# A change to a kernel

A Trainium2 kernel in Tile for eight cores. Each change is traced through the code before it is run; then its result is given, and at the end why.

## The inputs

From the reference program:

~~~python
D_MODEL = 1024
BATCH = 1
SEQ = 1024
DEPTH = 1
D_MIX = 2 * D_MODEL
SSD_WIDTH = D_MIX // 2
SSD_HEAD_DIM = 64
SSD_HEADS = SSD_WIDTH // SSD_HEAD_DIM
SSD_GROUPS = 2
SSD_HPG = SSD_HEADS // SSD_GROUPS
SSD_STATE = 128
CONV_WIDTH = 4
RET_WIDTH = D_MIX - SSD_WIDTH
RET_HEADS = 8
RET_V_DIM = RET_WIDTH // RET_HEADS
RET_QK_DIM = RET_V_DIM // 2
CHUNK = 128
D_FF = -(-8 * D_MODEL // (3 * 256)) * 256
ROPE_BASE = 10000.0
EPS = 1e-6
DT_MIN = 0.001
DT_MAX = 0.1
BC_WIDTH = SSD_GROUPS * SSD_STATE
CONV_CH = SSD_WIDTH + 2 * BC_WIDTH
QK_WIDTH = RET_HEADS * RET_QK_DIM
PROJ_SIZES = [SSD_WIDTH, CONV_CH, SSD_HEADS, QK_WIDTH, QK_WIDTH, RET_WIDTH, RET_WIDTH]
PROJ_SPLITS = [int(s) for s in np.cumsum(PROJ_SIZES)[:-1]]
D_PROJ = sum(PROJ_SIZES)
kernel_name = "hybrid_ssd_retention_parallel_heads"
_first_inputs = setup_float32
_narrow_inputs = setup_float32
~~~

The reference program's inputs, by name, type and shape, before any split over the cores:

~~~text
x: bfloat16 [1, 1024, 1024]
norm1_w: bfloat16 [1, 1024]
w_in: bfloat16 [1, 1024, 5648]
conv_w: bfloat16 [1, 4, 1536]
conv_b: bfloat16 [1, 1536]
dt_bias: bfloat16 [1, 16]
a_log: bfloat16 [1, 16]
d_skip: bfloat16 [1, 16]
ssd_norm_w: bfloat16 [1, 1024]
ret_norm_w: bfloat16 [1, 1024]
w_out: bfloat16 [1, 2048, 1024]
norm2_w: bfloat16 [1, 1024]
w_gate: bfloat16 [1, 1024, 2816]
w_up: bfloat16 [1, 1024, 2816]
w_down: bfloat16 [1, 2816, 1024]
final_norm_w: bfloat16 [1024]
~~~

## The kernel

This version passes the check below.

~~~python
import math
import numpy as np
import ml_dtypes
import concourse.bass as bass
import concourse.tile as tile
from concourse import mybir
from concourse.kernels.custom_comms.mesh import (
    tile_mesh_allgather_device,
    tile_mesh_alltoall_device,
)
from concourse.libnrt import (
    PhysicalAddress,
    get_dma_mask_from_physical,
    logical_to_physical_core_id,
)
from contextlib import ExitStack
BF = mybir.dt.bfloat16
F32 = mybir.dt.float32
ACT = mybir.ActivationFunctionType
ALU = mybir.AluOpType
GROUPS = [list(range(8))]
D = 1024
S = 1024
FF = 2816
EPS = 1e-6
NPRE = 5
def input_shard_spec():
    return {}
def _bf(a):
    return np.ascontiguousarray(np.asarray(a, dtype=np.float32).astype(ml_dtypes.bfloat16))
def _constants():
    f = np.float32
    c = {}
    c["ident"] = _bf(np.eye(128))
    perm = np.zeros((128, 128), f)
    for b in (0, 64):
        for m in range(32):
            perm[b + m + 32, b + m] = -1.0
            perm[b + m, b + m + 32] = 1.0
    c["perm"] = _bf(perm)
    half = 32
    inv = (10000.0 ** (-np.arange(half, dtype=np.float64) / half))
    ang = np.arange(S, dtype=np.float64)[None, :] * inv[:, None]
    cos = np.tile(np.cos(ang), (4, 1))
    sin = np.tile(np.sin(ang), (4, 1))
    cos[64:] *= 0.125
    sin[64:] *= 0.125
    c["cos"] = _bf(cos)
    c["sin"] = _bf(sin)
    lg = np.log1p(-np.exp2(-5.0 - np.arange(8, dtype=np.float64)))
    pos = np.arange(128, dtype=np.float64)
    diff = pos[None, :] - pos[:, None]
    mask = np.where(diff[None] >= 0, np.exp(np.maximum(diff, 0)[None] * lg[:, None, None]), 0.0)
    qd = np.exp((pos + 1)[None, :] * lg[:, None])
    qdb = np.broadcast_to(qd[:, None, :], (8, 128, 128))
    c["rethead"] = _bf(np.concatenate([mask, qdb], axis=2).reshape(1024, 256))
    kd = np.exp((127 - pos)[None, :] * lg[:, None])
    cd = np.broadcast_to(np.exp(128 * lg)[:, None], (8, 128))
    c["retsc"] = np.ascontiguousarray(np.stack([kd, cd], axis=2).astype(f).reshape(1024, 2))
    c["tri"] = np.where(diff >= 0, 1.0, 0.0).astype(f)
    sel = np.zeros((96, 32), f)
    for r in range(96):
        if r % 32 < 16:
            sel[r, r % 32] = 1.0
            sel[r, 16 + r % 32] = -1.0
    c["sel"] = _bf(sel)
    return c
def kernel(tc, ins, outs):
    nc = tc.nc
    pid = nc.partition_id()
    cst = {k: nc.inline_tensor(v, name="c_" + k) for k, v in _constants().items()}
    x_d = ins["x"][0]
    win = ins["w_in"][0].rearrange("(k p) n -> p k n", p=128)
    blk = pid // 2
    half = pid % 2
    grp = pid // 4
    es = ExitStack()
    with es:
        es.enter_context(nc.allow_non_contiguous_dma(reason="params"))
        wp = es.enter_context(tc.tile_pool(name="wp", bufs=1))
        fp = es.enter_context(tc.tile_pool(name="ffw", bufs=NPRE))
        ps = es.enter_context(tc.tile_pool(name="ps", bufs=6, space=bass.MemoryType.PSUM))
        pt = es.enter_context(tc.tile_pool(name="pt", bufs=2, space=bass.MemoryType.PSUM))
        sb = es.enter_context(tc.tile_pool(name="sb", bufs=1))
        rot = es.enter_context(tc.tile_pool(name="rot", bufs=2))
        es.enter_context(tc.manual_schedule())
        def T(shape, dt, name, tag=None):
            return sb.tile(shape, dt, name=name, tag=tag or name)
        def pst(name="p"):
            return ps.tile([128, 512], F32, name=name, tag="p")
        def ptt(name="t"):
            return pt.tile([128, 1024], BF, name=name, tag="t")
        def warm(n):
            p = pt.tile([128, 512], F32, name="warm", tag="t")
            for i in range(n):
                nc.tensor.matmul(p[:], ones[:], ones[:].unsqueeze(1).broadcast_to([128, 4, 128]), start=True, stop=True)
        def load_w(eng, w, off, n, o=0):
            eng.dma_start(w[:, :, o : o + n], win[:, :, bass.ds(off, n)])
        def table(eng, name, shape, dt, src):
            t = T(shape, dt, name)
            eng.dma_start(t[:], src)
            return t
        def col(name):
            return ins[name].rearrange("a c -> c a")
        def lane(name):
            return ins[name][0].rearrange("(k p) -> p k", p=128)
        hTh = [T([128, 9, 2, 128], BF, f"hT{i}") for i in range(4)]
        cc1 = ExitStack()
        cc = cc1.enter_context(tc.collective(replica_groups=GROUPS, shared_outs=[t[:] for t in hTh], sems=4))
        mhalf = T([128, 1], F32, "mhalf")
        nc.gpsimd.memset(mhalf[:], -0.5)
        wbc = T([128, 8, 128], BF, "wbc")
        wx = T([128, 8, 128], BF, "wx")
        wv = T([128, 8, 130], BF, "wv")
        wqk = T([128, 8, 128], BF, "wqk")
        wz = T([128, 8, 128], BF, "wz")
        wg_ = T([128, 8, 128], BF, "wgr")
        xo = table(nc.sync, "xo", [128, D], BF, x_d[bass.ds(pid * 128, 128), :])
        n1 = table(nc.sync, "n1", [128, 8], BF, lane("norm1_w"))
        ident = table(nc.sync, "ident", [128, 128], BF, cst["ident"][:, :])
        load_w(nc.sync, wbc, blk * 128 + 2048, 128)
        load_w(nc.sync, wv, pid * 128 + 3600, 128)
        cw = T([128, 2, 4], BF, "cw")
        cb = T([128, 2], BF, "cb")
        cwd = ins["conv_w"][0].rearrange("k c -> c k")
        for i, off, eng in ((1, blk * 128 + 1024, nc.gpsimd), (0, pid * 128, nc.sync)):
            eng.dma_start(cw[:, i, :], cwd[bass.ds(off, 128), :])
            eng.dma_start(cb[:, i : i + 1], col("conv_b")[bass.ds(off, 128), :])
        def gate(t):
            nc.vector.memset(t, 0.0)
        nc.scalar.preload_act_table_set("silu_and_others")
        epst = T([128, 1], F32, "epst")
        nc.vector.memset(epst[:], EPS)
        ones = T([128, 128], BF, "ones")
        nc.vector.memset(ones[:], 1.0)
        onesf = T([128, 128], F32, "onesf")
        nc.vector.memset(onesf[:], 1.0)
        for i in range(4):
            nc.vector.memset(hTh[i][:, 0, :, 125:128], 0.0)
        def rms_pow(ss):
            ms = rot.tile([128, 1], F32, name="ms")
            nc.vector.tensor_scalar(ms[:], ss[:, 0:1], ss[:, 1:2], EPS, op0=ALU.add, op1=ALU.add)
            r = rot.tile([128, 1], F32, name="r")
            nc.gpsimd.tensor_tensor(r[:], ms[:], mhalf[:], op=ALU.pow)
            return r
        def sq_act(src, ss):
            junk = rot.tile([128, 512], BF, name="junk")
            nc.scalar.activation(junk[:, 0 : src.shape[-1]], src, ACT.Square, scale=1.0 / 32, accum_out=ss)
        def sq_dve(src, ss):
            junk = rot.tile([128, 512], BF, name="junk2", tag="ta")
            nc.vector.scalar_tensor_tensor(junk[:], src, 1.0 / D, src, op0=ALU.mult, op1=ALU.mult, accum_out=ss)
        warm(11)
        ss = rot.tile([128, 2], F32, name="ss")
        sq_act(xo[:, 0:512], ss[:, 0:1])
        sq_dve(xo[:, 512:1024], ss[:, 1:2])
        r = rms_pow(ss)
        xn = T([128, D], BF, "xn", "L")
        nc.vector.tensor_scalar(xn[:, 0:512], xo[:, 0:512], r[:], None, op0=ALU.mult)
        nc.vector.tensor_scalar(xn[:, 512:1024], xo[:, 512:1024], r[:], None, op0=ALU.mult)
        hown = [T([128, 4, 128], BF, f"hown{i}") for i in range(2)]
        waits = []
        for i in range(4):
            p = ptt()
            for k in range(2):
                ch = i * 2 + k
                nc.tensor.transpose(p[:, k * 128 : (k + 1) * 128], xn[:, ch * 128 : (ch + 1) * 128], ident[:])
            if i == 1:
                gate(wv[0:1, 0, 128:129])
                load_w(nc.sync, wv, pid * 2 + 2560, 2, 128)
            k0 = (i % 2) * 2
            own = hown[i // 2][:, k0 : k0 + 2, :]
            nc.vector.tensor_tensor(
                own,
                p[:, 0:256].rearrange("p (k t) -> p k t", k=2),
                n1[:, i * 2 : i * 2 + 2].unsqueeze(2).broadcast_to([128, 2, 128]),
                op=ALU.mult,
            )
            dst = hTh[i][:, 1:9]
            inc = cc.remote_dma_broadcast_einops(
                dst.rearrange("p r k t -> p r (k t)"),
                own.rearrange("p k t -> p (k t)"),
                remote_sem=cc.sems[i],
                repeat="R p f -> S p R f",
            )
            waits.append((cc.sems[i], inc, hTh[i][:]))
        for sem, inc, dst in waits:
            cc.wait_inc(sem, inc, acquire=[dst])
        cc1.close()
        warm(10)
        cwf = T([128, 2, 4], F32, "cwf")
        nc.vector.tensor_copy(cwf[:], cw[:])
        cbf = T([128, 2], F32, "cbf")
        nc.vector.tensor_copy(cbf[:], cb[:])
        dg = T([128, 2, 4, 128], BF, "dg")
        for i in (1, 0):
            for k in range(4):
                nc.vector.tensor_scalar(dg[:, i, k, :], ident[:], cwf[:, i, k : k + 1], None, op0=ALU.mult)
        vm = T([128, 8], F32, "vm")
        nc.vector.tensor_reduce(vm[:], wv[:, :, 0:128], axis=mybir.AxisListType.X, op=ALU.add)
        nc.vector.tensor_scalar(vm[:], vm[:], 1.0 / 128, None, op0=ALU.mult)
        for k in range(8):
            nc.vector.tensor_scalar(wv[:, k, 0:128], wv[:, k, 0:128], vm[:, k : k + 1], None, op0=ALU.subtract)
        gate(wqk[0:1, 0, 0:1])
        load_w(nc.sync, wqk, pid * 64 + 2576, 64)
        load_w(nc.sync, wqk, pid * 64 + 3088, 64, 64)
        dtb = table(nc.sync, "dtb", [128, 2], BF, ins["dt_bias"][0:1, bass.ds(pid * 2, 2)].broadcast_to([128, 2]))
        alog = table(nc.sync, "alog", [128, 2], BF, ins["a_log"][0:1, bass.ds(pid * 2, 2)].broadcast_to([128, 2]))
        dsk = T([128, 1], BF, "dsk")
        for h in range(2):
            nc.sync.dma_start(
                dsk[h * 64 : (h + 1) * 64, :], col("d_skip")[bass.ds(pid * 2 + h, 1), :].broadcast_to([64, 1])
            )
        perm = table(nc.sync, "perm", [128, 128], BF, cst["perm"][:, :])
        cosT = table(nc.sync, "cosT", [128, S], BF, cst["cos"][:, :])
        sinT = table(nc.sync, "sinT", [128, S], BF, cst["sin"][:, :])
        tri = table(nc.sync, "tri", [128, 128], F32, cst["tri"][:, :])
        sel = table(nc.sync, "sel", [96, 32], BF, cst["sel"][:, :])
        rh = table(nc.sync, "rh", [128, 256], BF, cst["rethead"][bass.ds(pid * 128, 128), :])
        rs = table(nc.sync, "rs", [128, 2], F32, cst["retsc"][bass.ds(pid * 128, 128), :])
        load_w(nc.sync, wx, pid * 128 + 1024, 128)
        def htok(k, lo, n):
            return hTh[k // 2][:, 1 + lo : 1 + lo + n, k % 2, :]
        def proj(w, hf):
            p = pst()
            for k in range(8):
                nc.tensor.matmul(p[:], w[:, k, :], htok(k, hf * 4, 4), start=(k == 0), stop=(k == 7))
            return p
        ubc = T([128, 3 + 512], BF, "ubc")
        v = T([128, 8, 128], BF, "v")
        dtr = T([128, 8, 2], F32, "dtr")
        pm = pst()
        ph = pst()
        pvs = [pst() for c in range(4)]
        for kk in (range(0, 2), range(2, 4), range(4, 6), range(6, 8)):
            for k in kk:
                nc.tensor.matmul(
                    pm[:], wbc[:, k, :], hTh[k // 2][:, bass.ds(half * 4 + 1, 4), k % 2, :], start=(k == 0), stop=(k == 7)
                )
            for k in kk:
                nc.tensor.matmul(
                    ph[:, 0:3], wbc[:, k, :], hTh[k // 2][:, bass.ds(half * 4, 1), k % 2, 125:128], start=(k == 0), stop=(k == 7)
                )
            for c in range(4):
                for k in kk:
                    nc.tensor.matmul(pvs[c][:, 0:130], htok(k, c, 1), wv[:, k, :], start=(k == 0), stop=(k == 7))
        nc.vector.tensor_copy(ubc[:, 3:], pm[:])
        nc.vector.tensor_copy(ubc[:, 0:3], ph[:, 0:3])
        for c in range(4):
            nc.scalar.copy(v[:, c, :], pvs[c][:, 0:128])
            nc.vector.tensor_copy(dtr[:, c, :], pvs[c][:, 128:130])
        def vproj(c):
            p = pst()
            for j in range(2):
                for k in range(8):
                    nc.tensor.matmul(
                        p[:, j * 130 : (j + 1) * 130], htok(k, c + j, 1), wv[:, k, :], start=(k == 0), stop=(k == 7)
                    )
            pv = p[:, 0:260].rearrange("p (j n) -> p j n", j=2)
            nc.scalar.copy(v[:, c : c + 2, :], pv[:, :, 0:128])
            nc.vector.tensor_copy(dtr[:, c : c + 2, :], pv[:, :, 128:130])
        bco = T([128, 512], BF, "bco")
        p = pst()
        for k in range(4):
            nc.tensor.matmul(p[:], dg[:, 1, k, :], ubc[:, k : k + 512], start=(k == 0), stop=(k == 3))
        nc.scalar.activation(bco[:], p[:], ACT.Silu, bias=cbf[:, 1:2])
        ebc = T([128, 8, 512], BF, "ebc")
        tile_mesh_allgather_device(tc, ebc[:], bco[:], "R p f -> S p R f", replica_groups=GROUPS)
        vproj(4)
        vproj(6)
        gate(wz[0:1, 0, 0:1])
        load_w(nc.sync, wz, pid * 128, 128)
        load_w(nc.sync, wg_, pid * 128 + 4624, 128)
        rnw = table(nc.sync, "rnw", [128, 1], BF, col("ret_norm_w")[bass.ds(pid * 128, 128), :])
        snw = table(nc.sync, "snw", [128, 8], BF, lane("ssd_norm_w"))
        n2 = table(nc.sync, "n2", [128, 8], BF, lane("norm2_w"))
        fnw = table(nc.sync, "fnw", [128, D], BF, ins["final_norm_w"][:].unsqueeze(0).broadcast_to([128, D]))
        wo = wp.tile([128, 16, D], BF, name="wo")
        wod = ins["w_out"][0].rearrange("(k p) n -> p k n", p=128)
        wgd = ins["w_gate"][0].rearrange("(k p) n -> p k n", p=128)
        wud = ins["w_up"][0].rearrange("(k p) n -> p k n", p=128)
        wdd = ins["w_down"][0].rearrange("(k p) n -> p k n", p=128)
        fw = {}
        def ffn_loads(g, tags=None):
            if tags:
                fg = T([128, 8, 256], BF, f"fg{g}", tags[0])[:]
                fu = T([128, 8, 256], BF, f"fu{g}", tags[1])[:]
                fd = T([128, 2, D], BF, f"fd{g}", tags[2])[:]
            else:
                fg = fp.tile([128, 8, 256], BF, name="fg")[:]
                fu = fp.tile([128, 8, 256], BF, name="fu")[:]
                fd = fp.tile([128, 2, D], BF, name="fd")[:]
            fw[g] = (fg, fu, fd)
            return [
                (fg, wgd[:, :, g * 256 : (g + 1) * 256]),
                (fu, wud[:, :, g * 256 : (g + 1) * 256]),
                (fd, wdd[:, 2 * g : 2 * g + 2, :]),
            ]
        pending = [(wo[:, k : k + 4, :], wod[:, k : k + 4, :]) for k in (0, 4, 8, 12)]
        for g in range(NPRE):
            pending += ffn_loads(g)
        def release(n):
            todo = pending[:n]
            del pending[:n]
            if todo:
                gate(todo[0][0][0:1, 0, 0:1])
            for dst, src in todo:
                nc.sync.dma_start(dst, src)
        nc.vector.tensor_tensor(dtr[:], dtr[:], dtb[:].unsqueeze(1).broadcast_to([128, 8, 2]), op=ALU.add)
        nc.scalar.preload_act_table_set("natural_log_exp_and_others")
        aneg = T([128, 2], F32, "aneg")
        nc.scalar.activation(aneg[:], alog[:], ACT.Exp)
        ab = T([128, 8, 2], F32, "ab")
        nc.scalar.activation(ab[:], dtr[:], ACT.Abs)
        nc.scalar.activation(ab[:], ab[:], ACT.Exp, scale=-1.0)
        nc.scalar.activation(ab[:], ab[:], ACT.Ln, bias=1.0)
        qk = T([128, S], BF, "qk")
        ux = T([128, 3 + S], BF, "ux")
        cX = T([128, S], BF, "cX")
        qT = T([64, S], BF, "qT")
        kT = T([64, S], BF, "kT")
        qd = T([64, S], BF, "qd")
        nc.vector.memset(ux[:, 0:3], 0.0)
        tst = T([96, 128], BF, "tst")
        nc.vector.memset(tst[:], 0.0)
        dskf = T([128, 1], F32, "dskf")
        nc.vector.tensor_copy(dskf[:], dsk[:])
        dgd = T([128, 128], BF, "dgd")
        nc.vector.tensor_scalar(dgd[:], ident[:], dskf[:], None, op0=ALU.mult)
        rnwf = T([128, 1], F32, "rnwf")
        nc.vector.tensor_copy(rnwf[:], rnw[:])
        p = proj(wqk, 0)
        nc.scalar.copy(qk[:, 0:512], p[:])
        dt = T([128, 8, 2], F32, "dt")
        nc.vector.scalar_tensor_tensor(dt[:], dtr[:], 0.0, ab[:], op0=ALU.max, op1=ALU.add)
        dta = T([128, 16], F32, "dta")
        nc.vector.scalar_tensor_tensor(
            dta[:].rearrange("p (c h) -> p c h", h=2),
            dt[:],
            -1.0,
            aneg[:].unsqueeze(1).broadcast_to([128, 8, 2]),
            op0=ALU.mult,
            op1=ALU.mult,
        )
        p1 = pst()
        for k in range(4):
            nc.tensor.matmul(p1[:], wqk[:, k, :], htok(k, 4, 4), start=(k == 0), stop=False)
        pd = pst()
        nc.tensor.matmul(pd[0:16, 128:256], dta[:], tri[:], start=True, stop=True)
        nc.tensor.matmul(pd[:, 0:16], tri[:], dta[:], start=True, stop=True)
        nc.tensor.matmul(pd[:, 16:32], onesf[:], dta[:], start=True, stop=True)
        for k in range(4, 8):
            nc.tensor.matmul(p1[:], wqk[:, k, :], htok(k, 4, 4), start=False, stop=(k == 7))
        nc.scalar.copy(qk[:, 512:1024], p1[:])
        prot = [pst()]
        nc.tensor.matmul(prot[0][:], perm[:], qk[:, 0:512], start=True, stop=True)
        def rotary(hf):
            sl = slice(hf * 512, (hf + 1) * 512)
            ta = rot.tile([128, 512], BF, name="ta")
            tb = rot.tile([128, 512], BF, name="tb")
            nc.vector.tensor_tensor(tb[:], qk[:, sl], cosT[:, sl], op=ALU.mult)
            yield
            nc.vector.tensor_tensor(ta[:], prot[hf][:], sinT[:, sl], op=ALU.mult)
            yield
            nc.vector.tensor_tensor(qT[:, sl], ta[0:64, :], tb[0:64, :], op=ALU.add)
            yield
            nc.vector.tensor_tensor(kT[:, sl], ta[64:128, :], tb[64:128, :], op=ALU.add)
            nc.gpsimd.tensor_tensor(
                qd[:, sl].rearrange("p (c l) -> p c l", c=4),
                qT[:, sl].rearrange("p (c l) -> p c l", c=4),
                rh[0:64, 128:256].unsqueeze(1).broadcast_to([64, 4, 128]),
                op=ALU.mult,
            )
            yield
        r0 = rotary(0)
        acT = T([16, 128], F32, "acT")
        nc.vector.tensor_copy(acT[:], pd[0:16, 128:256])
        acs = T([128, 32], F32, "acs")
        nc.vector.tensor_copy(acs[:], pd[:, 0:32])
        for i in range(3):
            tb16 = T([16, 128], BF, f"tb16{i}")
            nc.vector.tensor_copy(tb16[:], acT[:])
            next(r0)
            nc.vector.tensor_copy(tst[32 * i : 32 * i + 16, :], tb16[:])
            if i < 2:
                acT2 = T([16, 128], F32, f"acT{i}")
                nc.vector.tensor_tensor(acT2[:], acT[:], tb16[:], op=ALU.subtract)
                acT = acT2
        next(r0)
        release(1)
        dece = T([128, 16], F32, "dece")
        nc.vector.tensor_tensor(dece[:], acs[:, 16:32], acs[:, 0:16], op=ALU.subtract)
        nc.scalar.activation(dece[:], dece[:], ACT.Exp)
        cdec = T([128, 16], F32, "cdec")
        nc.scalar.activation(cdec[:], acs[:, 16:32], ACT.Exp)
        p = proj(wx, 0)
        nc.scalar.copy(ux[:, 3:515], p[:])
        prot.append(pst())
        nc.tensor.matmul(prot[1][:], perm[:], qk[:, 512:1024], start=True, stop=True)
        for _ in rotary(1):
            pass
        release(2)
        p = proj(wx, 1)
        nc.scalar.copy(ux[:, 515:1027], p[:])
        cB = T([128, S], BF, "cB")
        cC = T([128, S], BF, "cC")
        nc.gpsimd.tensor_copy(cB[:].rearrange("p (r f) -> p r f", r=2), ebc[:, bass.ds(grp * 2, 2), :])
        nc.gpsimd.tensor_copy(cC[:].rearrange("p (r f) -> p r f", r=2), ebc[:, bass.ds(grp * 2 + 4, 2), :])
        L = T([128, 16, 128], BF, "L")
        E = T([128, 16, 128], BF, "E")
        def decay(g):
            p = pst()
            for j in range(4):
                ch = g * 4 + j
                nc.tensor.matmul(
                    p[:, j * 128 : (j + 1) * 128],
                    sel[:, ch : ch + 1].broadcast_to([96, 128]),
                    tst[:],
                    start=True,
                    stop=True,
                )
            pv = p[:].rearrange("p (c l) -> p c l", c=4)
            nc.scalar.activation(E[:, g * 4 : g * 4 + 4, :], pv, ACT.Exp)
            lp = rot.tile([128, 4, 128], F32, name="lp", tag="rstd")
            for j in range(4):
                ch = g * 4 + j
                nc.vector.tensor_scalar(
                    lp[:, j, :], pv[:, j, :], acs[:, ch : ch + 1], 0.0, op0=ALU.subtract, op1=ALU.min
                )
            nc.scalar.activation(L[:, g * 4 : g * 4 + 4, :], lp[:], ACT.Exp)
        decay(0)
        decay(1)
        scT = T([128, 8, 128], BF, "scT")
        for hf in range(2):
            p = pst()
            for j in range(4):
                cs = slice((hf * 4 + j) * 128, (hf * 4 + j + 1) * 128)
                nc.tensor.matmul(p[:, j * 128 : (j + 1) * 128], kT[:, cs], qT[:, cs], start=True, stop=True)
            nc.vector.tensor_tensor(
                scT[:, hf * 4 : hf * 4 + 4, :],
                p[:].rearrange("p (c l) -> p c l", c=4),
                rh[:, 0:128].unsqueeze(1).broadcast_to([128, 4, 128]),
                op=ALU.mult,
            )
        release(2)
        snwf = T([128, 8], F32, "snwf")
        nc.vector.tensor_copy(snwf[:], snw[:])
        def wo_scale(k):
            nc.gpsimd.tensor_scalar(wo[:, k, :], wo[:, k, :], snwf[:, k : k + 1], None, op0=ALU.mult)
        kt = T([128, 8, 64], BF, "ktok")
        p = ptt()
        for c in range(8):
            nc.tensor.transpose(p[:, c * 64 : (c + 1) * 64], kT[:, c * 128 : (c + 1) * 128], ident[0:64, 0:64])
        nc.scalar.mul(kt[:].rearrange("p c d -> p (c d)"), p[:, 0:512], rs[:, 0:1])
        decay(2)
        decay(3)
        Bt = T([128, 8, 128], BF, "Bt", "wv")
        p = ptt()
        for c in range(8):
            nc.tensor.transpose(p[:, c * 128 : (c + 1) * 128], cB[:, c * 128 : (c + 1) * 128], ident[:])
        nc.scalar.copy(Bt[:].rearrange("p c n -> p (c n)"), p[:])
        cbs = []
        for hf in range(2):
            p = pst()
            for j in range(4):
                cs = slice((hf * 4 + j) * 128, (hf * 4 + j + 1) * 128)
                nc.tensor.matmul(p[:, j * 128 : (j + 1) * 128], cB[:, cs], cC[:, cs], start=True, stop=True)
            cb1 = rot.tile([128, 512], BF, name="cbs", tag="tb")
            nc.vector.tensor_tensor(
                cb1[:].rearrange("p (c l) -> p c l", c=4),
                p[:].rearrange("p (c l) -> p c l", c=4),
                tri[:].unsqueeze(1).broadcast_to([128, 4, 128]),
                op=ALU.mult,
            )
            cbs.append(cb1)
        release(2)
        nc.scalar.preload_act_table_set("silu_and_others")
        for hf in range(2):
            p = pst()
            for k in range(4):
                nc.tensor.matmul(
                    p[:], dg[:, 0, k, :], ux[:, hf * 512 + k : hf * 512 + k + 512], start=(k == 0), stop=(k == 3)
                )
            nc.scalar.activation(cX[:, hf * 512 : (hf + 1) * 512], p[:], ACT.Silu, bias=cbf[:, 0:1])
        rst = T([64, 8, 128], F32, "rst")
        rsb = T([64, 8, 128], BF, "rsb")
        for hf in range(2):
            p = pst()
            for j in range(4):
                c = hf * 4 + j
                if c < 7:
                    nc.tensor.matmul(p[0:64, j * 128 : (j + 1) * 128], kt[:, c, :], v[:, c, :], start=True, stop=True)
            for j in range(4):
                c = hf * 4 + j
                if c == 0:
                    nc.vector.tensor_copy(rst[:, 1, :], p[0:64, 0:128])
                elif c < 7:
                    nc.vector.scalar_tensor_tensor(
                        rst[:, c + 1, :], rst[:, c, :], rs[0:64, 1:2], p[0:64, j * 128 : (j + 1) * 128], op0=ALU.mult, op1=ALU.add
                    )
        for k in range(4):
            wo_scale(k)
        nc.gpsimd.tensor_copy(rsb[:, 1:8, :], rst[:, 1:8, :])
        zs = T([128, S], BF, "zs")
        gs = T([128, S], BF, "gs")
        p = proj(wg_, 0)
        nc.scalar.activation(gs[:, 0:512], p[:], ACT.Silu)
        xd = T([128, 16, 64], BF, "xd", "wbc")
        xe = T([128, 16, 64], BF, "xe", "wx")
        p = ptt()
        for c in range(8):
            nc.tensor.transpose(p[:, c * 128 : (c + 1) * 128], cX[:, c * 128 : (c + 1) * 128], ident[:])
        nc.vector.tensor_tensor(
            xd[:],
            p[:].rearrange("p (c q) -> p c q", c=16),
            dt[:].rearrange("p c h -> p (c h)").unsqueeze(2).broadcast_to([128, 16, 64]),
            op=ALU.mult,
        )
        release(1)
        nc.gpsimd.tensor_tensor(xe[:], xd[:], dece[:].unsqueeze(2).broadcast_to([128, 16, 64]), op=ALU.mult)
        for k in range(4, 8):
            wo_scale(k)
        p = proj(wg_, 1)
        nc.scalar.activation(gs[:, 512:1024], p[:], ACT.Silu)
        Cs = E[:].rearrange("p (c h) l -> p c h l", h=2)
        sc = L[:].rearrange("p (c h) l -> p c h l", h=2)
        for hf in range(2):
            nc.vector.tensor_tensor(
                sc[:, hf * 4 : hf * 4 + 4],
                sc[:, hf * 4 : hf * 4 + 4],
                cbs[hf][:].rearrange("p (c l) -> p c l", c=4).unsqueeze(2).broadcast_to([128, 4, 2, 128]),
                op=ALU.mult,
            )
        release(2)
        nc.vector.tensor_tensor(
            Cs,
            Cs,
            cC[:].rearrange("p (c l) -> p c l", c=8).unsqueeze(2).broadcast_to([128, 8, 2, 128]),
            op=ALU.mult,
        )
        p = proj(wz, 0)
        nc.scalar.activation(zs[:, 0:512], p[:], ACT.Silu)
        sst = T([128, 8, 2, 64], F32, "sst")
        ssb = T([128, 8, 128], BF, "ssb", "wqk")
        for hf in range(2):
            p = pst()
            for j in range(4):
                c = hf * 4 + j
                if c < 7:
                    nc.tensor.matmul(
                        p[:, j * 128 : (j + 1) * 128],
                        Bt[:, c, :],
                        xe[:, 2 * c : 2 * c + 2, :].rearrange("p h q -> p (h q)"),
                        start=True,
                        stop=True,
                    )
            for j in range(4):
                c = hf * 4 + j
                if c == 0:
                    nc.vector.tensor_copy(sst[:, 1, :, :].rearrange("p h q -> p (h q)"), p[:, 0:128])
                elif c < 7:
                    for h in range(2):
                        nc.vector.scalar_tensor_tensor(
                            sst[:, c + 1, h, :],
                            sst[:, c, h, :],
                            cdec[:, 2 * c + h : 2 * c + h + 1],
                            p[:, j * 128 + h * 64 : j * 128 + h * 64 + 64],
                            op0=ALU.mult,
                            op1=ALU.add,
                        )
        nc.gpsimd.tensor_copy(ssb[:, 1:8, :], sst[:, 1:8].rearrange("p c h q -> p c (h q)"))
        release(2)
        p = proj(wz, 1)
        nc.scalar.activation(zs[:, 512:1024], p[:], ACT.Silu)
        nc.scalar.preload_act_table_set("natural_log_exp_and_others")
        rrecv = T([128, 8, 128], BF, "rrecv", "wgr")
        srecv = T([128, 8, 128], BF, "srecv", "ux")
        coll = ExitStack()
        cca = coll.enter_context(tc.collective(replica_groups=GROUPS, shared_outs=[rrecv[:], srecv[:]], sems=2))
        rbuf = T([128, S], BF, "rbuf", "cosT")
        py = []
        sqs = []
        for hf in range(2):
            p = pst()
            for j in range(4):
                c = hf * 4 + j
                o = p[:, j * 128 : (j + 1) * 128]
                nc.tensor.matmul(o, v[:, c, :], scT[:, c, :], start=True, stop=(c == 0))
                if c:
                    nc.tensor.matmul(o, rsb[:, c, :], qd[:, c * 128 : (c + 1) * 128], start=False, stop=True)
            sq = rot.tile([128, 512], BF, name="sq", tag="junk")
            nc.scalar.activation(sq[:], p[:], ACT.Square)
            py.append(p)
            sqs.append(sq)
        yns = []
        for hf in range(2):
            yn = rot.tile([128, 512], BF, name="yn", tag="ta")
            nc.vector.scalar_tensor_tensor(
                yn[:], py[hf][:], rnwf[:], gs[:, hf * 512 : (hf + 1) * 512], op0=ALU.mult, op1=ALU.mult
            )
            yns.append(yn)
        sbuf = T([128, S], BF, "sbufy", "wz")
        def ssd_out(hf):
            sl = slice(hf * 512, (hf + 1) * 512)
            p = pst()
            nc.tensor.matmul(p[:], dgd[:], cX[:, sl], start=True, stop=False)
            for j in range(4):
                c = hf * 4 + j
                for h in range(2):
                    o = p[64 * h : 64 * h + 64, j * 128 : (j + 1) * 128]
                    if c:
                        nc.tensor.matmul(o, ssb[:, c, h * 64 : h * 64 + 64], Cs[:, c, h, :], start=False, stop=False)
                    nc.tensor.matmul(o, xd[:, 2 * c + h, :], sc[:, c, h, :], start=False, stop=(j == 3))
            nc.vector.tensor_tensor(sbuf[:, sl], p[:], zs[:, sl], op=ALU.mult)
        p2s = []
        ssd_out(0)
        for hf in range(2):
            p2 = pst()
            nc.tensor.matmul(p2[:], ones[:], sqs[hf][:], start=True, stop=True)
            p2s.append(p2)
        ssd_out(1)
        warm(7)
        for hf in range(2):
            rstd = rot.tile([128, 512], F32, name="rstd")
            nc.scalar.activation(rstd[:], p2s[hf][:], ACT.Ln, bias=epst[:], scale=1.0 / 128)
            nc.scalar.activation(rstd[:], rstd[:], ACT.Exp, scale=-0.5)
            nc.vector.tensor_tensor(rbuf[:, hf * 512 : (hf + 1) * 512], yns[hf][:], rstd[:], op=ALU.mult)
        incs2 = cca.remote_dma_broadcast_einops(
            srecv[:], sbuf[:].rearrange("p (s f) -> p s f", s=8), remote_sem=cca.sems[1], rearrange="R P S F -> S P R F"
        )
        cca.wait_inc(cca.sems[1], incs2, acquire=[srecv[:]])
        incr = cca.remote_dma_broadcast_einops(
            rrecv[:], rbuf[:].rearrange("p (s f) -> p s f", s=8), remote_sem=cca.sems[0], rearrange="R P S F -> S P R F"
        )
        cca.wait_inc(cca.sems[0], incr, acquire=[rrecv[:]])
        coll.close()
        pending += ffn_loads(NPRE, ("hT0", "hT1", "sst"))
        pending += ffn_loads(NPRE + 1, ("hT2", "hT3", "E"))
        release(len(pending))
        sy2 = T([128, 8, 128], BF, "sy2", "sinT")
        nc.vector.tensor_tensor(sy2[:], srecv[:], srecv[:], op=ALU.mult)
        po = [[None, None], [None, None]]
        def sproj(g, o):
            p = pst()
            for k in range(4):
                nc.tensor.matmul(
                    p[:], srecv[:, g * 4 + k, :], wo[:, g * 4 + k, o * 512 : (o + 1) * 512], start=(k == 0), stop=(k == 3)
                )
            po[g][o] = p
        sproj(0, 0)
        pss = pt.tile([128, 512], F32, name="pss", tag="t")
        for k in range(8):
            g = k // 4
            nc.tensor.matmul(pss[:, g : g + 1], sy2[:, k, :], ones[:, 0:1], start=(k % 4 == 0), stop=(k % 4 == 3))
        sproj(1, 0)
        sproj(0, 1)
        sproj(1, 1)
        msg = T([128, 2], F32, "msg")
        nc.vector.tensor_scalar(msg[:], pss[:, 0:2], 1.0 / 512, EPS, op0=ALU.mult, op1=ALU.add)
        rg = T([128, 2], F32, "rg")
        nc.gpsimd.tensor_tensor(rg[:], msg[:], mhalf[:].broadcast_to([128, 2]), op=ALU.pow)
        x1 = T([128, D], F32, "x1", "rst")
        pr = []
        for o in range(2):
            sl = slice(o * 512, (o + 1) * 512)
            p = pst()
            for k in range(8):
                nc.tensor.matmul(p[:], rrecv[:, k, :], wo[:, 8 + k, sl], start=(k == 0), stop=(k == 7))
            pr.append(p)
        for o in range(2):
            sl = slice(o * 512, (o + 1) * 512)
            nc.vector.scalar_tensor_tensor(x1[:, sl], po[0][o][:], rg[:, 0:1], xo[:, sl], op0=ALU.mult, op1=ALU.add)
            nc.vector.scalar_tensor_tensor(x1[:, sl], po[1][o][:], rg[:, 1:2], x1[:, sl], op0=ALU.mult, op1=ALU.add)
        h2 = [T([128, 4, 128], BF, f"h2{i}", f"hown{i}") for i in range(2)]
        xb = T([128, D], BF, "xb", "L")
        ss = rot.tile([128, 2], F32, name="ss")
        for i in range(2):
            sl = slice(i * 512, (i + 1) * 512)
            nc.vector.tensor_tensor(xb[:, sl], pr[i][:], x1[:, sl], op=ALU.add)
            if i == 0:
                nc.vector.tensor_tensor(x1[:, sl], pr[i][:], x1[:, sl], op=ALU.add)
                sq_act(x1[:, sl], ss[:, 0:1])
        for i in range(2):
            if i == 1:
                warm(2)
            p = ptt()
            for k in range(4):
                nc.tensor.transpose(p[:, k * 128 : (k + 1) * 128], xb[:, (i * 4 + k) * 128 : (i * 4 + k + 1) * 128], ident[:])
            nc.vector.tensor_tensor(
                h2[i][:],
                p[:, 0:512].rearrange("p (k t) -> p k t", k=4),
                n2[:, i * 4 : i * 4 + 4].unsqueeze(2).broadcast_to([128, 4, 128]),
                op=ALU.mult,
            )
        nc.vector.tensor_tensor(x1[:, 512:1024], pr[1][:], x1[:, 512:1024], op=ALU.add)
        sq_act(x1[:, 512:1024], ss[:, 1:2])
        nc.scalar.preload_act_table_set("silu_and_others")
        rn = rms_pow(ss)
        drn = T([128, 128], F32, "drn")
        nc.vector.tensor_scalar(drn[:], ident[:], rn[:], None, op0=ALU.mult)
        rbc = T([128, 128], F32, "rbc")
        da = pst()
        db = pst()
        def down(g, au, halves=(0, 1)):
            fd = fw[g][2]
            for acc, o in [((da, 0), (db, 512))[i] for i in halves]:
                for j in range(2):
                    nc.tensor.matmul(
                        acc[:],
                        au[:, j * 128 : (j + 1) * 128],
                        fd[:, j, o : o + 512],
                        start=(g == 0 and j == 0),
                        stop=(g == 10 and j == 1),
                    )
        aus = {}
        for g in range(11):
            if g >= NPRE + 2:
                for dst, src in ffn_loads(g):
                    nc.sync.dma_start(dst, src)
            fg, fu, fd = fw[g]
            p = pst()
            for w, o in ((fg, 0), (fu, 256)):
                for j in range(2):
                    for k in range(8):
                        nc.tensor.matmul(
                            p[:, o + j * 128 : o + (j + 1) * 128],
                            w[:, k, j * 128 : (j + 1) * 128],
                            h2[k // 4][:, k % 4, :],
                            start=(k == 0),
                            stop=(k == 7),
                        )
            if g == 1:
                pr = pt.tile([128, 512], F32, name="prn", tag="t")
                nc.tensor.matmul(pr[:, 0:128], onesf[:], drn[:], start=True, stop=True)
                nc.scalar.copy(rbc[:], pr[:, 0:128])
            if g >= 2:
                down(g - 2, aus[g - 2])
            for gg, pp in ([] if g == 0 else [(0, p0), (1, p)] if g == 1 else [(g, p)]):
                gu = rot.tile([128, 512], BF, name="gu", tag="tb")
                nc.vector.tensor_tensor(
                    gu[:].rearrange("p (j t) -> p j t", j=4),
                    pp[:].rearrange("p (j t) -> p j t", j=4),
                    rbc[:].unsqueeze(1).broadcast_to([128, 4, 128]),
                    op=ALU.mult,
                )
                ga = rot.tile([128, 256], BF, name="ga")
                nc.scalar.activation(ga[:], gu[:, 0:256], ACT.Silu)
                au = T([128, 256], BF, "au", f"au{gg % 3}")
                nc.vector.tensor_tensor(au[:], ga[:], gu[:, 256:512], op=ALU.mult)
                aus[gg] = au
            p0 = p
        parts = [(1, 4, 0, "hT0"), (4, 8, 0, "hT1"), (1, 4, 1, "hT2"), (4, 8, 1, "hT3")]
        every = [T([128, b - a, 512], BF, f"every{a}{o}", tag) for a, b, o, tag in parts]
        for t in every:
            nc.gpsimd.memset(t[:], 0.0)
        cc9 = ExitStack()
        cc = cc9.enter_context(tc.collective(replica_groups=GROUPS, shared_outs=[t[:] for t in every], sems=4))
        down(9, aus[9], (0,))
        down(10, aus[10], (0,))
        down(9, aus[9], (1,))
        down(10, aus[10], (1,))
        ss = rot.tile([128, 4], F32, name="ss4")
        xf = T([128, D], F32, "xf", "ebc")
        nc.vector.tensor_tensor(x1[:, 0:512], da[:], x1[:, 0:512], op=ALU.add)
        sq_act(x1[:, 0:512], ss[:, 0:1])
        nc.vector.tensor_tensor(xf[:, 0:512], x1[:, 0:512], fnw[:, 0:512], op=ALU.mult)
        nc.vector.tensor_scalar(ss[:, 3:4], ss[:, 0:1], EPS, None, op0=ALU.add)
        for i in range(2):
            sl = slice(512 + i * 256, 768 + i * 256)
            nc.vector.tensor_tensor(x1[:, sl], db[:, i * 256 : (i + 1) * 256], x1[:, sl], op=ALU.add)
            sq_act(x1[:, sl], ss[:, 1 + i : 2 + i])
        ms = rot.tile([128, 1], F32, name="ms")
        nc.vector.tensor_scalar(ms[:], ss[:, 1:2], ss[:, 2:3], ss[:, 3:4], op0=ALU.add, op1=ALU.add)
        r = rot.tile([128, 1], F32, name="r")
        nc.gpsimd.tensor_tensor(r[:], ms[:], mhalf[:], op=ALU.pow)
        nc.vector.tensor_tensor(xf[:, 512:1024], x1[:, 512:1024], fnw[:, 512:1024], op=ALU.mult)
        yo = T([128, D], BF, "yo", "cB")
        nc.vector.tensor_scalar(yo[:, 0:512], xf[:, 0:512], r[:], None, op0=ALU.mult)
        nc.scalar.mul(yo[:, 512:1024], xf[:, 512:1024], r[:])
        od = outs[0][0].rearrange("(r p) f -> p r f", p=128)
        if True:
            for arm in tc.SwitchCoreId([mybir.EngineType.Pool]):
                base = arm.logical - arm.logical % 8
                me = arm.logical % 8
                phys = [logical_to_physical_core_id(base + q, arm.node_id_4) for q in range(8)]
                masks = [get_dma_mask_from_physical(q, phys[0]) for q in phys]
                if me == 0:
                    cc.wait_entry_barrier(synchronizes=[t[:] for t in every])
                    for i, (a, b, o, _) in enumerate(parts):
                        total = sum(bin(m).count("1") for m in masks[a:b])
                        cc.wait_inc(cc.sems[i], total, acquire=[every[i][:]])
                else:
                    pa = PhysicalAddress.from_phys(phys[0], node_id=arm.node_id_4)
                    for i, (a, b, o, _) in enumerate(parts):
                        if not a <= me < b:
                            continue
                        cc.remote_dma(
                            every[i][:, me - a, :],
                            yo[:, o * 512 : (o + 1) * 512],
                            remote_sem=cc.sems[i],
                            pid=pa.pnc,
                            routing_id=pa.rid,
                            dma_engine_mask=masks[me],
                        )
        cc9.close()
        nc.scalar.dma_start(od[:, 0, :], yo[:])
        for t, (a, b, o, _) in zip(every, parts):
            nc.sync.dma_start(od[:, a:b, o * 512 : (o + 1) * 512], t[:])
~~~

## The check

Each version is built for the chip and then run in the instruction-level simulator with its race detector on. The run must end, and the outputs must be finite and agree with the reference within bounds. A version can fail by a data race, a semaphore race, a deadlock, NaN or inf, wrong values, a read of memory that it has not written, or a refusal by the build. The simulator fills memory that was never written with NaN and refuses most reads of bytes that still belong to an earlier tile. Tile gives a tile its slot at its first write; tiles of one tag take their slots in the order in which the code first writes them, while other ready work may be reordered; a deadlock over slots is found when the kernel is built. The race detector takes semaphore waits and drains, with what follows from them, as order. Queue order serves between TensorE's matmuls and transposes, except in the row-tile case below; on another engine it does not order a compute instruction's write after an earlier compute instruction's read, whatever the distance. It also counts as data races, when nothing orders them, two engines on one PSUM bank and 32-partition quadrant, reads included; two matmuls from different row tiles of one tiling mode into one bank and quadrant; and two Pool instructions in which different Q7 cores both read or both write the same 16 partitions, the cores being counted from each operand's start partition. A wait on an engine's compute instruction covers its earlier compute instructions. Most reads of SBUF or PSUM bytes last written under another tensor's name are refused, padding included.

## Change 1, to the kernel above

~~~diff
--- before.py
+++ after.py
@@ -271,7 +271,7 @@
         load_w(nc.sync, wz, pid * 128, 128)
         load_w(nc.sync, wg_, pid * 128 + 4624, 128)
         rnw = table(nc.sync, "rnw", [128, 1], BF, col("ret_norm_w")[bass.ds(pid * 128, 128), :])
-        snw = table(nc.sync, "snw", [128, 8], BF, lane("ssd_norm_w"))
+        snw = table(nc.sync, "snw", [128, 1], BF, col("ssd_norm_w")[bass.ds(pid * 128, 128), :])
         n2 = table(nc.sync, "n2", [128, 8], BF, lane("norm2_w"))
         fnw = table(nc.sync, "fnw", [128, D], BF, ins["final_norm_w"][:].unsqueeze(0).broadcast_to([128, D]))
         wo = wp.tile([128, 16, D], BF, name="wo")
@@ -314,6 +314,8 @@
         nc.scalar.activation(ab[:], ab[:], ACT.Exp, scale=-1.0)
         nc.scalar.activation(ab[:], ab[:], ACT.Ln, bias=1.0)
         qk = T([128, S], BF, "qk")
+        cB = T([128, S], BF, "cB")
+        cC = T([128, S], BF, "cC")
         ux = T([128, 3 + S], BF, "ux")
         cX = T([128, S], BF, "cX")
         qT = T([64, S], BF, "qT")
@@ -326,8 +328,8 @@
         nc.vector.tensor_copy(dskf[:], dsk[:])
         dgd = T([128, 128], BF, "dgd")
         nc.vector.tensor_scalar(dgd[:], ident[:], dskf[:], None, op0=ALU.mult)
-        rnwf = T([128, 1], F32, "rnwf")
-        nc.vector.tensor_copy(rnwf[:], rnw[:])
+        nc.gpsimd.tensor_copy(cB[:].rearrange("p (r f) -> p r f", r=2), ebc[:, bass.ds(grp * 2, 2), :])
+        nc.gpsimd.tensor_copy(cC[:].rearrange("p (r f) -> p r f", r=2), ebc[:, bass.ds(grp * 2 + 4, 2), :])
         p = proj(wqk, 0)
         nc.scalar.copy(qk[:, 0:512], p[:])
         dt = T([128, 8, 2], F32, "dt")
@@ -401,10 +403,6 @@
         release(2)
         p = proj(wx, 1)
         nc.scalar.copy(ux[:, 515:1027], p[:])
-        cB = T([128, S], BF, "cB")
-        cC = T([128, S], BF, "cC")
-        nc.gpsimd.tensor_copy(cB[:].rearrange("p (r f) -> p r f", r=2), ebc[:, bass.ds(grp * 2, 2), :])
-        nc.gpsimd.tensor_copy(cC[:].rearrange("p (r f) -> p r f", r=2), ebc[:, bass.ds(grp * 2 + 4, 2), :])
         L = T([128, 16, 128], BF, "L")
         E = T([128, 16, 128], BF, "E")
         def decay(g):
@@ -423,10 +421,13 @@
             lp = rot.tile([128, 4, 128], F32, name="lp", tag="rstd")
             for j in range(4):
                 ch = g * 4 + j
-                nc.vector.tensor_scalar(
-                    lp[:, j, :], pv[:, j, :], acs[:, ch : ch + 1], 0.0, op0=ALU.subtract, op1=ALU.min
-                )
-            nc.scalar.activation(L[:, g * 4 : g * 4 + 4, :], lp[:], ACT.Exp)
+                if g % 2 == 0:
+                    nc.vector.tensor_scalar(
+                        lp[:, j, :], pv[:, j, :], acs[:, ch : ch + 1], 0.0, op0=ALU.subtract, op1=ALU.min
+                    )
+                else:
+                    nc.scalar.activation(lp[:, j, :], pv[:, j, :], ACT.Relu, bias=acs[:, ch : ch + 1], scale=-1.0)
+            nc.scalar.activation(L[:, g * 4 : g * 4 + 4, :], lp[:], ACT.Exp, scale=1.0 if g % 2 == 0 else -1.0)
         decay(0)
         decay(1)
         scT = T([128, 8, 128], BF, "scT")
@@ -442,10 +443,6 @@
                 op=ALU.mult,
             )
         release(2)
-        snwf = T([128, 8], F32, "snwf")
-        nc.vector.tensor_copy(snwf[:], snw[:])
-        def wo_scale(k):
-            nc.gpsimd.tensor_scalar(wo[:, k, :], wo[:, k, :], snwf[:, k : k + 1], None, op0=ALU.mult)
         kt = T([128, 8, 64], BF, "ktok")
         p = ptt()
         for c in range(8):
@@ -497,8 +494,6 @@
                     nc.vector.scalar_tensor_tensor(
                         rst[:, c + 1, :], rst[:, c, :], rs[0:64, 1:2], p[0:64, j * 128 : (j + 1) * 128], op0=ALU.mult, op1=ALU.add
                     )
-        for k in range(4):
-            wo_scale(k)
         nc.gpsimd.tensor_copy(rsb[:, 1:8, :], rst[:, 1:8, :])
         zs = T([128, S], BF, "zs")
         gs = T([128, S], BF, "gs")
@@ -517,8 +512,6 @@
         )
         release(1)
         nc.gpsimd.tensor_tensor(xe[:], xd[:], dece[:].unsqueeze(2).broadcast_to([128, 16, 64]), op=ALU.mult)
-        for k in range(4, 8):
-            wo_scale(k)
         p = proj(wg_, 1)
         nc.scalar.activation(gs[:, 512:1024], p[:], ACT.Silu)
         Cs = E[:].rearrange("p (c h) l -> p c h l", h=2)
@@ -539,6 +532,10 @@
         )
         p = proj(wz, 0)
         nc.scalar.activation(zs[:, 0:512], p[:], ACT.Silu)
+        rnwf = T([128, 1], F32, "rnwf")
+        nc.vector.tensor_copy(rnwf[:], rnw[:])
+        snwf = T([128, 1], F32, "snwf")
+        nc.vector.tensor_copy(snwf[:], snw[:])
         sst = T([128, 8, 2, 64], F32, "sst")
         ssb = T([128, 8, 128], BF, "ssb", "wqk")
         for hf in range(2):
@@ -572,11 +569,11 @@
         p = proj(wz, 1)
         nc.scalar.activation(zs[:, 512:1024], p[:], ACT.Silu)
         nc.scalar.preload_act_table_set("natural_log_exp_and_others")
-        rrecv = T([128, 8, 128], BF, "rrecv", "wgr")
+        rrecv = T([128, 8, 130], BF, "rrecv", "wgr")
         srecv = T([128, 8, 128], BF, "srecv", "ux")
         coll = ExitStack()
         cca = coll.enter_context(tc.collective(replica_groups=GROUPS, shared_outs=[rrecv[:], srecv[:]], sems=2))
-        rbuf = T([128, S], BF, "rbuf", "cosT")
+        rbuf = T([128, 8, 130], BF, "rbuf", "cosT")
         py = []
         sqs = []
         for hf in range(2):
@@ -610,34 +607,48 @@
                     if c:
                         nc.tensor.matmul(o, ssb[:, c, h * 64 : h * 64 + 64], Cs[:, c, h, :], start=False, stop=False)
                     nc.tensor.matmul(o, xd[:, 2 * c + h, :], sc[:, c, h, :], start=False, stop=(j == 3))
-            nc.vector.tensor_tensor(sbuf[:, sl], p[:], zs[:, sl], op=ALU.mult)
+            return p
+        psq = ptt("psq")[:].bitcast(F32)
+        def ssd_evac(hf, p):
+            sl = slice(hf * 512, (hf + 1) * 512)
+            u = rot.tile([128, 512], BF, name="u", tag="tb")
+            nc.vector.tensor_tensor(u[:], p[:], zs[:, sl], op=ALU.mult)
+            nc.vector.tensor_scalar(sbuf[:, sl], u[:], snwf[:], None, op0=ALU.mult)
+            su = rot.tile([128, 512], BF, name="su", tag="junk")
+            nc.scalar.activation(su[:], u[:], ACT.Square, scale=1.0 / math.sqrt(512))
+            return su
         p2s = []
-        ssd_out(0)
+        pso = [ssd_out(0)]
         for hf in range(2):
             p2 = pst()
             nc.tensor.matmul(p2[:], ones[:], sqs[hf][:], start=True, stop=True)
             p2s.append(p2)
-        ssd_out(1)
-        warm(7)
+        sus = [ssd_evac(0, pso[0])]
+        pso.append(ssd_out(1))
+        sus.append(ssd_evac(1, pso[1]))
         for hf in range(2):
             rstd = rot.tile([128, 512], F32, name="rstd")
             nc.scalar.activation(rstd[:], p2s[hf][:], ACT.Ln, bias=epst[:], scale=1.0 / 128)
             nc.scalar.activation(rstd[:], rstd[:], ACT.Exp, scale=-0.5)
-            nc.vector.tensor_tensor(rbuf[:, hf * 512 : (hf + 1) * 512], yns[hf][:], rstd[:], op=ALU.mult)
+            nc.vector.tensor_tensor(rbuf[:, hf * 4 : hf * 4 + 4, 0:128], yns[hf][:].rearrange("p (s f) -> p s f", s=4), rstd[:].rearrange("p (s f) -> p s f", s=4), op=ALU.mult)
+        for c in range(8):
+            nc.tensor.matmul(
+                psq[:, c : c + 1], sus[c // 4][:, (c % 4) * 128 : (c % 4 + 1) * 128], ones[:, 0:1], start=True, stop=True
+            )
+        warm(7)
+        nc.vector.tensor_copy(rbuf[:, :, 128:130].bitcast(F32), psq[:, 0:8].unsqueeze(2))
         incs2 = cca.remote_dma_broadcast_einops(
             srecv[:], sbuf[:].rearrange("p (s f) -> p s f", s=8), remote_sem=cca.sems[1], rearrange="R P S F -> S P R F"
         )
         cca.wait_inc(cca.sems[1], incs2, acquire=[srecv[:]])
         incr = cca.remote_dma_broadcast_einops(
-            rrecv[:], rbuf[:].rearrange("p (s f) -> p s f", s=8), remote_sem=cca.sems[0], rearrange="R P S F -> S P R F"
+            rrecv[:], rbuf[:], remote_sem=cca.sems[0], rearrange="R P S F -> S P R F"
         )
         cca.wait_inc(cca.sems[0], incr, acquire=[rrecv[:]])
         coll.close()
         pending += ffn_loads(NPRE, ("hT0", "hT1", "sst"))
         pending += ffn_loads(NPRE + 1, ("hT2", "hT3", "E"))
         release(len(pending))
-        sy2 = T([128, 8, 128], BF, "sy2", "sinT")
-        nc.vector.tensor_tensor(sy2[:], srecv[:], srecv[:], op=ALU.mult)
         po = [[None, None], [None, None]]
         def sproj(g, o):
             p = pst()
@@ -647,15 +658,17 @@
                 )
             po[g][o] = p
         sproj(0, 0)
-        pss = pt.tile([128, 512], F32, name="pss", tag="t")
-        for k in range(8):
-            g = k // 4
-            nc.tensor.matmul(pss[:, g : g + 1], sy2[:, k, :], ones[:, 0:1], start=(k % 4 == 0), stop=(k % 4 == 3))
         sproj(1, 0)
         sproj(0, 1)
         sproj(1, 1)
         msg = T([128, 2], F32, "msg")
-        nc.vector.tensor_scalar(msg[:], pss[:, 0:2], 1.0 / 512, EPS, op0=ALU.mult, op1=ALU.add)
+        nc.vector.tensor_reduce(
+            msg[:],
+            rrecv[:, :, 128:130].bitcast(F32).rearrange("p (g r) o -> p g (r o)", g=2),
+            axis=mybir.AxisListType.X,
+            op=ALU.add,
+        )
+        nc.vector.tensor_scalar(msg[:], msg[:], EPS, None, op0=ALU.add)
         rg = T([128, 2], F32, "rg")
         nc.gpsimd.tensor_tensor(rg[:], msg[:], mhalf[:].broadcast_to([128, 2]), op=ALU.pow)
         x1 = T([128, D], F32, "x1", "rst")
@@ -664,7 +677,7 @@
             sl = slice(o * 512, (o + 1) * 512)
             p = pst()
             for k in range(8):
-                nc.tensor.matmul(p[:], rrecv[:, k, :], wo[:, 8 + k, sl], start=(k == 0), stop=(k == 7))
+                nc.tensor.matmul(p[:], rrecv[:, k, 0:128], wo[:, 8 + k, sl], start=(k == 0), stop=(k == 7))
             pr.append(p)
         for o in range(2):
             sl = slice(o * 512, (o + 1) * 512)
~~~

### Trace

1. Hunks in order.
- `snw` becomes [128, 1], the core's own 128 channels.
- `cB`/`cC` and their Pool copies move ahead of `proj(wqk, 0)`.
- `rnwf` moves to after the first `wz` projection.
- `decay` for odd `g` makes `lp` on ScalarE by Relu.
- `wo_scale` and its eight Pool writes of `wo` go.
- `snwf` becomes [128, 1].
- `rrecv` (tag `wgr`) and `rbuf` (tag `cosT`) grow to [128, 8, 130].
- `ssd_out` returns its PSUM tile; `ssd_evac` adds `u` (tag `tb`) and `su` (tag `junk`); `psq` uses PSUM tag `t`.
- `warm(7)` moves behind the `psq` matmuls.
- `sy2` and `pss` go; `msg` is reduced from `rrecv`.
- The `wo` matmul slices `0:128`.

2. `snw`: does the slice match the old weight? The old form scaled `wo[:, k, :]` by channel k*128+p, and `srecv[:, k]` comes from core k. Core `pid` now loads rows pid*128 to pid*128+127 through `col`, so its partition p gets channel pid*128+p. Core 0 has 0–127, core 3 has 384–511, core 7 has 896–1023. The scale commutes with the projection, and the squares are taken from `u`, before the weight. The algebra holds.

3. `cB`/`cC`: who writes `ebc` first? `tile_mesh_allgather_device(tc, ebc[:], ...)` precedes the copies, which carry a dependency on it. Pool may stall there for the gather; could the gather need a later Pool instruction? Its source `bco` comes from PE and ScalarE work already written. The next Pool work printed is `qd` in `rotary`, which the gather does not need. No cycle appears. Both operands start at partition 0, so each Q7 core keeps its own partitions.

4. `decay(1)`: the sign. `Relu(-1*pv + acs)` is max(acs-pv, 0), the negative of the old min(pv-acs, 0); `scale=-1.0` restores it before Exp. Trips g=0 and 2 keep VectorE with scale 1, g=1 and 3 use ScalarE. `acs` is F32 and a [128, 1] column is a legal bias. Is Relu in the active set? The Trainium skill's ScalarE page says cheap functions such as relu appear in every set, so the logarithm/exponential set has it. `lp` is then written and read by the same engine as tracked tile accesses, and Tile puts the wait. For odd g only ScalarE reads that PSUM bank.

5. Removed `wo_scale`: the `wo` matmuls lose the Pool writes, not the loads. `pending` holds 4+15=19 entries; releases of 1,2,2,2,1,2,2 take 12, and `release(len(pending))` takes the rest. All four `wo` pieces are released first, and the matmuls depend on those DMAs directly.

6. `rnwf`, `snwf`: `rnw` and `snw` are loaded near `fnw`, and the copies come before `yn` and `ssd_evac`. Both are F32 [128, 1], legal scalars.

7. PSUM slots in `ps`, six: py0, py1, pso0, p2 twice, pso1 make exactly six. Could PE wait on a slot whose release follows it? pso1 is the sixth, so none of these six needs another of them released. Earlier `p` tiles are drained by work already written. Later the four `sproj` tiles and two `pr` tiles wait on `yn`, `u` and Ln, none of which needs those tiles. Fine.

8. `rot` slots. `junk`, two: `su0` takes the slot of sq0, whose reader is p2 matmul 0, written before `ssd_evac(0, ...)`; `su1` takes that of sq1, read by p2 matmul 1, also earlier. `tb`, two: u0 and u1 replace the `cbs` pair, last read by the `sc` multiply. `ta` still holds both `yns`. Queue orders: PE does py, pso0, p2s, pso1, psq, warm; VectorE does yn0, yn1, u0, sbuf0, u1, sbuf1, rbuf halves, psq copy; ScalarE does squares, su0, su1, Ln, Exp. Each waits only backwards.

9. `psq = ptt("psq")[:].bitcast(F32)`: 1024 bf16 is 2048 bytes, one bank, 512 F32. The matmul output is F32 with M=128, N=1. For c=0 it reads `sus[0][:, 0:128]`, c=3 `sus[0][:, 384:512]`, c=4 `sus[1][:, 0:128]`, c=7 `sus[1][:, 384:512]`. Does `start=True` on c=1 harm c=0? The skill's PSUM page says first_mm clears bits over the bank, not data; each column is one complete matmul, so none accumulates. VectorE copies after all eight, and `warm(7)` writes the other `t` slot. Only VectorE reads this bank, ordered by its dependency.

10. `rbuf`: are all bytes written? Halves cover slots 0–3 and 4–7, columns 0–127; the `psq` copy covers 128–129 in every slot. The bitcast starts at byte 256 of a 260-byte row: element 64, step 65 in F32, 4-byte aligned. Shapes are [128, 8, 1] on both sides. Nothing is left unwritten.

11. Do packed F32 halves look like NaN when seen as bf16? A low half can carry an all-ones exponent. The remote DMA copies bf16 to bf16 with no cast, and arithmetic reads only the F32 view; matmul reads `0:128`. The printed check names NaN in an output or on the way, and whether a moved bit pattern counts is not shown. This stays a small doubt.

12. `rrecv`: destination and source both have shape [128, 8, 130], and the same `incr` expression feeds `wait_inc`. Slot c of core r lands in `rrecv[:, r]` on core c. `wg_` was last read by `proj(wg_, 1)`, before the collective.

13. `msg`: the view [128, 8, 1] becomes [128, 2, 4], reduced to [128, 2], so cores 0–3 and 4–7 are summed separately. Each contribution is a sum of u²/512 over 128 channels, four give the mean over 512; EPS follows. That equals the old value up to rounding. Input and output are F32, so no low-precision sum. `rrecv` is acquired first.

14. Space, padded to 32 bytes: wo 32768, ffw 61440, rot 11520, and the `sb` tags sum to 106368 with the two tags at 2080. The total is 212096 against about 208 KiB, about 700 left. Growth is 64 bytes. What the gather helper allocates is not printed, so the remaining margin carries a slight risk.

15. Weighing: no certain fault was met. The riskiest new access is the F32 pair inside `rbuf`, and `nc.vector.tensor_copy(rbuf[:, :, 128:130].bitcast(F32), psq[:, 0:8].unsqueeze(2))` closes its coverage and alignment, with the F32 view in `msg` reading it back. Remaining doubt lies in bf16-looking NaN patterns on the wire and the 64 bytes. The forecast is that the version passes.

Verdict before the run: it passes the check (chance of passing: 83 in 100).

### Result

The version produced NaN or inf.

~~~text
concourse.bass_interp.WorkerFailure: Worker process crashed during simulation: 1 (exit code 1), 8 (exit code 1)
Worker 1 raised bass_rust.NonfiniteError: rbuf_774 has 1 nan elements, 0.006009615384615385%
(The other workers' errors are in this exception's `raised`, and on stderr.)
~~~

## Trying a fix

Step 11's doubt is the fault: worker 1's `rbuf_774` has 1 NaN in 0.006009615384615385% of a read, so 16640 = 128 × 130 bf16 elements, one slice of the `rbuf` send. Both carried columns must be finite bf16; a rounded value plus its remainder supplies that and keeps the width.

~~~diff
--- before.py
+++ after.py
@@ -637,5 +637,8 @@
             )
         warm(7)
-        nc.vector.tensor_copy(rbuf[:, :, 128:130].bitcast(F32), psq[:, 0:8].unsqueeze(2))
+        nc.vector.tensor_copy(rbuf[:, :, 128:129], psq[:, 0:8].unsqueeze(2))
+        nc.vector.tensor_tensor(
+            rbuf[:, :, 129:130], psq[:, 0:8].unsqueeze(2), rbuf[:, :, 128:129], op=ALU.subtract
+        )
         incs2 = cca.remote_dma_broadcast_einops(
             srecv[:], sbuf[:].rearrange("p (s f) -> p s f", s=8), remote_sem=cca.sems[1], rearrange="R P S F -> S P R F"
@@ -662,8 +665,10 @@
         sproj(0, 1)
         sproj(1, 1)
+        msr = T([128, 8], F32, "msr")
+        nc.vector.tensor_reduce(msr[:], rrecv[:, :, 128:130], axis=mybir.AxisListType.X, op=ALU.add)
         msg = T([128, 2], F32, "msg")
         nc.vector.tensor_reduce(
             msg[:],
-            rrecv[:, :, 128:130].bitcast(F32).rearrange("p (g r) o -> p g (r o)", g=2),
+            msr[:].rearrange("p (g r) -> p g r", g=2),
             axis=mybir.AxisListType.X,
             op=ALU.add,
~~~

Every element sent is now a finite bf16 number, and rounded part plus remainder keeps about 16 significant bits of each sum of squares. The receiver adds the pair, then four cores per group, in F32. `msr` takes 32 of the about 700 bytes that step 14 counts as left. The subtraction has only one PSUM input. The run stopped at the send, so a later fault could still be hidden, but none was found. Chance of passing: 88 in 100.

The patched version passed the check.

The run confirms that the NaN patterns came from the packed F32 halves: with both columns ordinary bf16 numbers, the check passes. The patch removes the NaN patterns, which only the check refuses, and keeps the change whole, at the price of about eight bits of each sum, one more subtraction and one more reduction. The printed code sends no other F32 bits under a bf16 type. The two hunks were not tested apart, and the patched version was not run on a chip.

## Why change 1 failed

The lower half of an F32 is sixteen mantissa bits; read as bf16 it is a NaN if bits 14 to 7 are all ones and bits 6 to 0 are not all zero. Before the change no sum was sent: `pss` was built from `srecv` after arrival.

On a chip only the checker objects: the DMA page calls the default operation a memcpy, source and destination are both BF so nothing is cast, and `msg` reads the bits back as F32.

The trace in hindsight. Step 11 asked the right question and weighed it wrongly: "The remote DMA copies bf16 to bf16 with no cast, and arithmetic reads only the F32 view". That settles the chip, not the check, which lists "NaN or inf" as a failure and does not limit it to arithmetic. The step's "in an output or on the way" is not in the printed check, and it left the matter as "a small doubt" without counting.

The count was available from the printed shapes: 1024 low halves per core, eight cores, roughly one in 258 a NaN when the low mantissa bits are evenly spread, so about 32 expected. `rbuf` and `rrecv` are declared BF and the broadcast takes `rbuf[:]` unviewed.

Step 15 named the very line at fault and still forecast a pass.

To carry over. When a change packs F32 bits into a bf16 tile, list every access that reads those bytes as bf16, a DMA included, and count how many low halves can hold an all-ones exponent; under a checker that rejects NaN on the way, that is a likely failure even where no arithmetic touches them.
